# A change to a kernel

A Trainium2 kernel in raw Bass. Each change is traced through the code before it is run; then its result is given, and at the end why.

## The inputs

From the reference program:

~~~python
D_MODEL = 1024
BATCH = 1
SEQ = 1024
DEPTH = 1
N_Q_HEADS = 8
N_KV_HEADS = 2
HEAD_DIM = 64
Q_GROUP = N_Q_HEADS // N_KV_HEADS
ATTN_WIDTH = N_Q_HEADS * HEAD_DIM
KV_WIDTH = N_KV_HEADS * HEAD_DIM
WINDOW = 128
BLOCK = 128
N_BUCKETS = 32
MAX_DISTANCE = 128
NEG_INF = -1e30
SSM_WIDTH = D_MODEL // 2
SSM_GROUP = 16
SSM_GROUPS = SSM_WIDTH // SSM_GROUP
SSM_STATE = 64
DT_MIN = 1e-3
DT_MAX = 1e-1
N_BRANCHES = 2
D_FF = 4 * D_MODEL
IN_WIDTH = ATTN_WIDTH + 2 * KV_WIDTH + SSM_WIDTH + N_BRANCHES * D_MODEL
SPLITS = (ATTN_WIDTH, ATTN_WIDTH + KV_WIDTH, ATTN_WIDTH + 2 * KV_WIDTH,
          ATTN_WIDTH + 2 * KV_WIDTH + SSM_WIDTH, ATTN_WIDTH + 2 * KV_WIDTH + SSM_WIDTH + D_MODEL)
RMS_EPS = 1e-6
CHUNK = 128
A_GROUPS = 8
A_WIDTH = 512
A_HEAD = A_WIDTH // A_GROUPS
B_WIDTH = 512
CONV_WIDTH = 3
C_WIDTH = 512
POOL_WINDOWS = (2, 4, 8, 16)
C_GROUP = C_WIDTH // len(POOL_WINDOWS)
IN_TOTAL = 3 * A_WIDTH + 4 * B_WIDTH + 2 * C_WIDTH + 3 * D_MODEL
LN_EPS = 1e-5
def setup_inputs(seed=0):
    out = dict(first_inputs(seed))
    for name, value in second_inputs(seed + 1).items():
        if name != "x":
            out[name + "_2"] = value
    return out
def setup_inputs(seed=0):
    import zlib
    import numpy as np
    out = dict(_drawn_inputs(seed))
    spreads = {}
    factors = {'sinks': 6.553, 'lam_re': 8.0}
    for name, (base, spread) in spreads.items():
        noise = np.random.default_rng([zlib.crc32(name.encode()), seed]).standard_normal(out[name].shape)
        drawn = base * np.exp(spread * noise) if base else spread * noise
        out[name] = __import__('jax').numpy.asarray(drawn.astype(out[name].dtype))
    for name, factor in factors.items():
        out[name] = (out[name] * factor).astype(out[name].dtype)
    return out
~~~

## The kernel

This version passes the check below. Parts that the changes do not touch are left out, as marked.

~~~python
import concourse.bass as bass
from concourse import mybir
from contextlib import ExitStack
import numpy as np
P = 128
SEQ, D = 1024, 1024
KD = D // P
MT = SEQ // P
HEADS, KV, HD = 8, 2, 64
BUCKETS, WINDOW, MAXD = 32, 128, 128
G, C, NS = 32, 16, 64
TAU = 8
# ... lines 13 to 15 left out
KW = W4 // P
FF = 4096
FCH = FF // W4
# ... lines 19 to 27 left out
START, KOF = {}, []
for _name, _n, _k in STAGES:
    START[_name] = len(KOF)
# ... lines 31 to 36 left out
NT = len(KOF)
# ... lines 38 to 52 left out
def hybrid_kernel(nc, io, out):
# ... lines 54 to 58 left out
    with ctx:
# ... lines 60 to 63 left out
        def sem(name):
            return ctx.enter_context(nc.semaphore(name))
# ... lines 66 to 68 left out
        WH = at("WH", [P, 2, KD, P], 16, f32r)
        WL = at("WL", [P, 2, KD, P], 24, f32r)
        vec = at("vec", [P, 448], 32)
        RA = at("RA", [P, SEQ], 34)
        RP = at("RP", [P, SEQ], 38)
        ACC = at("ACC", [P, SEQ], 42)
        S = at("S", [P, 2, SEQ], 46)
        ident = at("ident", [P, P], 54)
        ones = at("ones", [P, P], 54.5)
        small = at("small", [P, 256], 55)
        XH, XL = at("XH", [P, KD, SEQ], 56, f32r), at("XL", [P, KD, SEQ], 88, f32r)
        XT = at("XT", [P, KD, SEQ], 120)
        xtok = at("xtok", [P, MT, D], 152)
        q, k_, v = at("q", [P, 4, SEQ], 120), at("k", [P, SEQ], 136), at("v", [P, MT, P], 140)
# ... lines 83 to 92 left out
        U = at("U", [P, G, CH], 88)
# ... lines 94 to 119 left out
        F = at("F", [P, KD, SEQ], 56)
        YH, YL = at("YH", [P, KD, SEQ], 88, f32r), at("YL", [P, KD, SEQ], 120, f32r)
        xr1 = at("xr1", [P, 3, SEQ], 152)
        HH, HL = at("HH", [P, KW, SEQ], 152, f32r), at("HL", [P, KW, SEQ], 168, f32r)
        xr2 = at("xr2", [P, 3, SEQ], 184)
        V2 = at("V2", [P, MT, W4], 56)
# ... lines 126 to 129 left out
        M = at("M", [P, KD, SEQ], 56)
# ... lines 131 to 134 left out
        WOH, WOL = at("WOH", [P, KD, D], 88, f32r), at("WOL", [P, KD, D], 120, f32r)
        NH, NL = at("NH", [P, KD, SEQ], 152, f32r), at("NL", [P, KD, SEQ], 56, f32r)
# ... lines 137 to 145 left out
        ms, rtok = column(KD), column(KD)
# ... lines 147 to 150 left out
        acc = [ctx.enter_context(nc.psum_tensor(f"acc{i}", [P, 1024], f32)) for i in range(2)]
        aux = [ctx.enter_context(nc.psum_tensor(f"aux{i}", [P, 1024], f32)) for i in range(2)]
        x_scr = [dram(f"x_scr{i}", [D, SEQ]) for i in range(3)]
# ... lines 154 to 157 left out
        w_hi, w_lo, tile_done = sem("w_hi"), sem("w_lo"), sem("tile_done")
# ... lines 159 to 163 left out
        xh_ready, xl_ready = sem("xh_ready"), sem("xl_ready")
        sq_ready, sq_added = sem("sq_ready"), sem("sq_added")
        mean_ready, ms_ready, rtok_ready = sem("mean_ready"), sem("ms_ready"), sem("rtok_ready")
        rdg_ready, rb_ready, r_ready = sem("rdiag_ready"), sem("rb_ready"), sem("r_ready")
        x_out = sem("residual_stored")
# ... lines 169 to 187 left out
        m_sum, mh_ready, ml_ready = sem("m_sum"), sem("mh_ready"), sem("ml_ready")
        ya_done, ys_done = sem("ya_done"), sem("ys_done")
        f_out = sem("f_evicted")
        f_scaled, x_added = sem("f_scaled"), sem("x_added")
# ... lines 192 to 198 stand in the diff
        bh, bl = sem("branch_hi"), sem("branch_lo")
        mg_s, mg_g, mg_y, mg_m = sem("mg_scaled"), sem("mg_gate"), sem("mg_product"), sem("mg_added")
        b1, b2, b3, b4, b5, b6 = [sem(f"b_step{i}") for i in range(6)]
        c1, c2, c3 = sem("c_scaled"), sem("c_silu"), sem("c_mixed")
        nh, nl, wo_hi, wo_lo = sem("nh_ready"), sem("nl_ready"), sem("wo_hi"), sem("wo_lo")
# ... lines 204 to 208 left out
        def row(t, f):
            return t[:, f, :] if isinstance(f, int) else t[:, ds(f, 1), :].rearrange("p o n -> p (o n)")
# ... lines 211 to 221 left out
        def first_turn(i):
            return isinstance(i, int) and i == 0
        def ev(T0):
            return evicted[T0 % 2]
        def ev_wait(eng, T0, per=0, i=0):
            eng.wait_ge(evicted[T0 % 2], plus(T0 // 2 + 1, per // 2, i))
        @block.sync
        def _(sp):
            def panel(p0, src, kb, per=0, i=0):
                if p0 >= 2:
                    sp.wait_ge(w_lo, plus(2 * (p0 - 1), 2 * per, i))
                sp.dma_start(raw[:, p0 % 2, 0:kb, :], src).then_inc(w_in_s[p0 % 2], 16)
            def cols(w, c, n=2 * P):
                return w[:, :, ds(c, n)] if not isinstance(c, int) else w[:, :, c:c + n]
            w1 = io["w_in"].rearrange("o (k p) n -> p (o k) n", p=P)
            w2 = io["w_in_2"].rearrange("o (k p) n -> p (o k) n", p=P)
# ... lines 238 to 244 stand in the diff
                            for a in range(2):
                                sp.dma_start(raw[:, pp, :, j * P + a * HD:j * P + (a + 1) * HD],
                                             qw[a, 2 * pp + j]).then_inc(w_in_s[pp], 16)
            panel(START["kv"] // 2, cols(w1, 512), 8)
            G0 = 512 + 2 * P + W4
            def gate_panels(i):
                for h in range(2):
                    panel(START["gate1"] // 2 + h, cols(w1, plus(G0 + h * 256, 512, i)), 8, 2, i)
# ... lines 253 to 256 left out
            sp.wait_ge(tile_done, START["u"] + 4)
# ... lines 258 to 263 left out
            with nc.allow_non_contiguous_dma("small parameters"):
                for n in range(2):
                    sp.wait_ge(u_out[n], 32)
                for g2 in range(2):
                    dst = slice(g2 * NS, (g2 + 1) * NS)
# ... lines 269 to 275 left out
                for g2 in range(2):
                    dst = slice(g2 * NS, (g2 + 1) * NS)
# ... lines 278 to 324 left out
            def residual(j, src, ring):
                sp.wait_ge(x_out, 16 * 8 * (j + 1))
                for f in range(KD):
                    n = 8 * j + f
                    if f >= 3:
                        sp.wait_ge(x_added, n - 2)
                    sp.dma_start(ring[:, f % 3, :], row(src.rearrange("(f p) t -> p f t", p=P), f)
                                 ).then_inc(xr_in[f % 3], 16)
# ... lines 333 to 336 left out
            def ff_panels(c):
                for h in range(1 if c == 0 else 0, 2):
                    panel(START["ff"] // 2 + h, cols(wf1, plus(256 * h, 512, c)), 8, 6, c)
                for h in range(4):
                    src = wf2[:, ds(c * KW, KW), 256 * h:256 * (h + 1)] if not isinstance(c, int) else \
# ... lines 342 to 348 left out
            sp.wait_ge(tile_done, START["v2"])
# ... lines 350 to 408 left out
        def _(act):
# ... lines 410 to 412 left out
            def hi(T0, per=0, i=0):
                if T0 >= NT:
                    return
                act.wait_ge(w_in_s[(T0 // 2) % 2], plus(w_count(T0), per // 4 * 16, i))
                if T0 >= 2:
                    act.wait_ge(tile_done, plus(T0 - 1, per, i))
                kb = KOF[T0]
                nc.scalar.activation(WH[:, T0 % 2, 0:kb, :],
                                     raw[:, (T0 // 2) % 2, 0:kb, (T0 % 2) * P:(T0 % 2 + 1) * P], ACT.Copy
                                     ).then_inc(w_hi, 1)
# ... lines 423 to 436 left out
            for m in range(0, MT, 2):
                act.wait_ge(xt_ready, m + 1)
                nc.scalar.activation(XT[:, :, m * P:(m + 1) * P], aux[0][:].rearrange("p (k t) -> p k t", k=KD),
                                     ACT.Copy).then_inc(xt_a, 1)
            hi(0)
            act.wait_ge(b_row, 1)
            nc.scalar.activation(brow[:], aux[1][0:HEADS, 0:ROWLEN], ACT.Copy).then_inc(b_rowsb, 1)
            act.wait_ge(b_rowsb, 1)
            act.dma_start(b_scr, brow[:].rearrange("h (o m) -> h o m", o=1).to_broadcast([HEADS, P, ROWLEN])
# ... lines 446 to 449 left out
            def square(src, f, n):
                if 8 * n + f >= 2:
                    act.wait_ge(sq_added, 8 * n + f - 1)
                nc.scalar.activation(S[:, f % 2, :], src[:, f, :], ACT.Square).then_inc(sq_ready, 1)
            def split_input(src, dst, gain, scr, j, n):
                for f in range(KD):
                    if j:
# ... lines 457 to 471 stand in the diff
                    nc.scalar.activation(gst[:, t % 2, :], S[:, t % 2, :], ACT.Sigmoid).then_inc(g_post, 1)
                    act.wait_ge(g_post, plus(t + 1, 4, i))
                    gd = g_scr.rearrange("(f p) t -> p f t", p=P)
                    act.dma_start(row(gd, plus(t, 4, i)), gst[:, t % 2, :]).then_inc(g_out[t % 2], 16)
            repeat(act, 4, gates)
            for t in range(4):
                if t < 3:
                    hi(START["u"] + t + 1)
                ev_wait(act, START["u"] + t)
                act.dma_start(u_scr[t * P:(t + 1) * P, :], ust[:, t % 2, :]).then_inc(u_out[t % 2], 16)
            units = [(n, g) for n in range(MT) for g in range(KV)]
            def exps(u):
                n, g = units[u]
                lo = P if n == 0 else 0
                act.wait_ge(nm_ready, u + 1)
                c = 4 * (u % 2)
                for j in range(4):
                    nc.scalar.activation(prob[:, u % 2, j, lo:], prob[:, u % 2, j, lo:], ACT.Exp,
# ... lines 490 to 510 left out
            for b in range(4):
                act.wait_ge(et_ready, b + 1)
                dst = (ETr, ETi)[b // 2]
# ... lines 514 to 536 left out
            def merge1(i):
                for t in range(4):
                    T0 = START["merge1"] + t
                    hi_next(T0, 4, i)
                    if t >= 2:
                        act.wait_ge(m_sum, plus(t - 1, 2, i))
                        nc.scalar.activation(row(MH, plus(t - 2, 2, i)), S[:, t % 2, :], ACT.Copy).then_inc(mh_ready, 1)
            repeat(act, 4, merge1)
            for t in range(8):
                T = START["wout"] + t
                hi(T + 1)
                ev_wait(act, T)
                square(F, t, 1)
            split_input(F, YH, g_pre2, x_scr[1], 1, 2)
            def ff(c):
                for t in range(12):
                    T0 = START["ff"] + t
                    hi_next(T0, 12, c)
                    if t < 4:
                        act.wait_ge(tile_done, plus(T0 + 1, 12, c))
                        if t >= 2 or not first_turn(c):
                            act.wait_ge(hl, plus(t - 1, 4, c))
# ... lines 559 to 582 stand in the diff
                else:
                    if t >= 6:
                        act.wait_ge(yA, t - 5)
                    nc.scalar.activation(Gb[t % 2][:], S[:, t % 2, :], ACT.Silu).then_inc(uA, 1)
            for t in range(KW):
                act.wait_ge(sg_mul, t + 1)
                nc.scalar.activation(BH[:, t, :], S[:, t % 2, :], ACT.Copy).then_inc(bh, 1)
            def merge2(stage, n):
                def turn(i):
                    for t in range(4):
                        T0 = START[stage] + t
                        hi_next(T0, 4, i)
                        if t < 2:
                            ev_wait(act, T0, 4, i)
# ... lines 597 to 599 left out
            for t in range(16):
                T = START["bx"] + t
                hi(T + 1)
                if t >= 12:
                    j = t - 12
                    ev_wait(act, T)
                    nc.scalar.activation(Gb[j % 2][:], S[:, j % 2, :], ACT.Silu).then_inc(b6, 1)
                    act.wait_ge(b4, j + 1)
                    nc.scalar.activation(BH[:, j, :], Y[:, j, :], ACT.Copy).then_inc(bh, 1)
            merge2("bmerge", 1)
            for t in range(12):
                T = START["cx"] + t
                hi(T + 1)
                if t < 4:
                    act.wait_ge(c1, t + 1)
                    nc.scalar.activation(BH[:, t, :], Gb[t % 2][:], ACT.Copy).then_inc(bh, 1)
                elif t < 8:
                    ev_wait(act, T)
                    nc.scalar.activation(Y[:, t - 4, :], S[:, t % 2, :], ACT.Silu).then_inc(c2, 1)
                else:
                    ev_wait(act, T)
                    nc.scalar.activation(BH[:, t - 8, :], S[:, t % 2, :], ACT.Copy).then_inc(bh, 1)
            merge2("cmerge", 2)
            for i in range(4):
# ... lines 624 to 634 stand in the diff
                    act.wait_ge(fsum, m)
                nc.scalar.activation(Gb[0][:], acc[m % 2][:], ACT.Square, accum_out=ss[:, m:m + 1]).then_inc(fsum, 1)
        @block.vector
        def _(dve):
            chain = [0]
            def link(ins):
                chain[0] += 1
                ins.then_inc(dchain, 1)
                dve.wait_ge(dchain, chain[0])
            TT, TS, STT = nc.vector.tensor_tensor, nc.vector.tensor_scalar, nc.vector.scalar_tensor_tensor
            def lo(T0, per=0, i=0):
                if T0 >= NT:
                    return
                dve.wait_ge(w_hi, plus(T0 + 1, per, i))
                kb = KOF[T0]
                TT(WL[:, T0 % 2, 0:kb, :], raw[:, (T0 // 2) % 2, 0:kb, (T0 % 2) * P:(T0 % 2 + 1) * P],
                   WH[:, T0 % 2, 0:kb, :].bitcast(f32), ALU.subtract).then_inc(w_lo, 1)
            def lo_next(T0, per, i):
                lo(T0 + 1 + per * i) if isinstance(i, int) else lo(T0 + 1, per, i)
            def done(T0, per=0, i=0):
                dve.wait_ge(tile_done, plus(T0 + 1, per, i))
# ... lines 656 to 658 left out
            for m in range(1, MT, 2):
                dve.wait_ge(xt_ready, m + 1)
                nc.vector.tensor_copy(XT[:, :, m * P:(m + 1) * P],
                                      aux[1][:].rearrange("p (k t) -> p k t", k=KD)).then_inc(xt_d, 1)
            lo(0)
            dve.wait_ge(c_in, 144)
            dve.wait_ge(id_in, 16)
            dve.wait_ge(xt_a, 4)
            dve.wait_ge(xt_d, 4)
            def split_tile(src, dh, dl, gain, f, j):
# ... lines 669 to 702 stand in the diff
            repeat(dve, 4, gates)
            for t in range(4):
                T = START["u"] + t
                if t < 3:
                    lo(T + 1)
# ... lines 708 to 710 left out
                TT(unperm(ust[:, t % 2, :]), perm(acc[T % 2][:]), perm(RA[:]), ALU.mult).then_inc(ev(T), 1)
            units = [(n, g) for n in range(MT) for g in range(KV)]
            dve.wait_ge(b_in, 16)
            dve.wait_ge(g_post, 16)
            def soft(u):
# ... lines 716 to 722 left out
                STT(L, acc[u % 2][:].rearrange("p (j s) -> p j s", j=4)[:, :, lo_:], HD ** -0.5,
                    bias[:, 4 * g:4 * g + 4, lo_:], ALU.mult, ALU.add).then_inc(s_read, 1)
# ... lines 725 to 730 left out
            for u, (n, g) in enumerate(units):
# ... lines 732 to 743 left out
                sl = (slice(None), slice(2 * g, 2 * g + 2), slice(n * P, (n + 1) * P))
# ... lines 745 to 812 left out
            for n in range(2):
                for t in range(4):
                    dve.wait_ge(ct_ready, 4 * n + 4)
                    src = aux[n][:].rearrange("p (t a b c) -> p t a b c", t=8, a=4, b=2)
                    dst = (Cr, Ci)[n]
# ... lines 818 to 875 left out
            for h in range(2):
                sl = slice(1024 * h, 1024 * (h + 1))
# ... lines 878 to 914 left out
            def merge1(i):
                for t in range(4):
# ... lines 917 to 920 left out
                    if t < 2:
                        if not first_turn(i):
                            dve.wait_ge(ml_ready, plus(t - 1, 2, i))
                        TT(S[:, t, :], acc[T0 % 2][:], gin[:, t, :], ALU.mult).then_inc(ev(T0), 1)
                    else:
                        if not first_turn(i):
                            dve.wait_ge(m_sum, plus(t - 3, 2, i))
                        gt = (ACC, RP)[t % 2]
                        TT(gt[:], acc[T0 % 2][:], gin[:, t, :], ALU.mult).then_inc(ev(T0), 1)
                        ev_wait(dve, T0, 4, i)
                        ev_wait(dve, T0 - 2, 4, i)
                        TT(S[:, t % 2, :], S[:, t % 2, :], gt[:], ALU.add).then_inc(m_sum, 1)
                        dve.wait_ge(mh_ready, plus(t - 1, 2, i))
                        f = plus(t - 2, 2, i)
                        TT(row(ML, f), S[:, t % 2, :], row(MH, f).bitcast(f32), ALU.subtract).then_inc(ml_ready, 1)
            repeat(dve, 4, merge1)
            for t in range(8):
                T = START["wout"] + t
# ... lines 939 to 944 stand in the diff
                    if f < KD:
# ... lines 946 to 956 stand in the diff
                    lo_next(T0, 12, c)
                    done(T0, 12, c)
                    if t < 4:
                        ev_wait(dve, T0, 12, c)
                        TT(S[:, t % 2, :], S[:, t % 2, :], S[:, t % 2, :], ALU.mult).then_inc(hsq, 1)
                        dve.wait_ge(hh, plus(t + 1, 4, c))
                        TT(HL[:, t, :], S[:, t % 2, :], HH[:, t, :].bitcast(f32), ALU.subtract).then_inc(hl, 1)
                    else:
                        f = t - 4
                        if first_turn(c):
# ... lines 967 to 994 stand in the diff
                dve.wait_ge(ln_r, t + 1)
                link(TS(vt, vt, ag[:, 0:1], lnr, ALU.subtract, ALU.mult))
# ... lines 997 to 1003 stand in the diff
                    dve.wait_ge(uA, t + 1)
                    TT(Y[:, t - 4, :], Y[:, t - 4, :], Gb[t % 2][:], ALU.mult).then_inc(yA, 1)
            for t in range(KW):
# ... lines 1007 to 1010 left out
                TT(S[:, t % 2, :].rearrange("p (n t) -> p n t", n=MT), aux[t % 2][:].rearrange("p (n t) -> p n t", n=MT),
                   bsb[:, t:t + 1, :].to_broadcast([P, MT, P]), ALU.add).then_inc(sg_add, 1)
# ... lines 1013 to 1016 left out
                TT(BL[:, t, :], S[:, t % 2, :], BH[:, t, :].bitcast(f32), ALU.subtract).then_inc(bl, 1)
            def merge2(stage, n):
                def turn(i):
                    for t in range(4):
# ... lines 1021 to 1023 left out
                        if t < 2:
                            if not first_turn(i):
# ... lines 1026 to 1069 left out
            for t in range(12):
# ... lines 1071 to 1074 left out
                if t < 4:
# ... lines 1076 to 1083 left out
                    src, shift, n = X0, 1, 0
                    while shift < w:
                        dst = S[:, n % 2, :]
                        link(TT(dst[:, shift:], src[:, shift:], src[:, :SEQ - shift], ALU.add))
                        link(nc.vector.tensor_copy(dst[:, :shift], src[:, :shift]))
                        src, shift, n = dst, 2 * shift, n + 1
                    link(TT(src[:, 0:16], src[:, 0:16], cnt[:, j, :], ALU.mult))
                    STT(Gb[j % 2][:], src, 1.0 / w, X0, ALU.mult, ALU.subtract).then_inc(c1, 1)
                    dve.wait_ge(bh, 8 + j + 1)
                    TT(BL[:, j, :], Gb[j % 2][:], BH[:, j, :].bitcast(f32), ALU.subtract).then_inc(bl, 1)
                elif t < 8:
# ... lines 1095 to 1098 left out
                    TT(S[:, t % 2, :], acc[T % 2][:], RA[:], ALU.mult).then_inc(ev(T), 1)
                else:
# ... lines 1101 to 1103 left out
                    STT(S[:, t % 2, :], acc[T % 2][:], psc[:, j:j + 1], Y[:, j, :], ALU.mult, ALU.mult).then_inc(ev(T), 1)
                    dve.wait_ge(bh, 12 + j + 1)
                    TT(BL[:, j, :], S[:, t % 2, :], BH[:, j, :].bitcast(f32), ALU.subtract).then_inc(bl, 1)
            dve.wait_ge(bl, 16)
            merge2("cmerge", 2)
            for i in range(4):
                p0 = NT // 2 + i
                dve.wait_ge(wo_hi, i + 1)
                TT(WOL[:, :, 256 * i:256 * (i + 1)], raw[:, p0 % 2],
                   WOH[:, :, 256 * i:256 * (i + 1)].bitcast(f32), ALU.subtract).then_inc(wo_lo, 1)
                for f in (2 * i, 2 * i + 1):
                    dve.wait_ge(nh, f + 1)
                    TT(NL[:, f, :], M[:, f, :], NH[:, f, :].bitcast(f32), ALU.subtract).then_inc(nl, 1)
            dve.wait_ge(p_in, 16)
            for m in range(MT):
                dve.wait_ge(fsum, m + 1)
                TS(fv[:, m:m + 1], ss[:, m:m + 1], 1.0 / D, RMS_EPS, ALU.mult, ALU.add).then_inc(fv_r, 1)
                dve.wait_ge(fr_r, m + 1)
                if m >= 2:
                    dve.wait_ge(stored[m % 2], 16 * (m // 2))
                STT(S[:, m % 2, :], acc[m % 2][:], fr[:, m:m + 1], fgb[:], ALU.mult, ALU.mult).then_inc(o_done, 1)
        @block.tensor
        def _(pe):
            mm = nc.tensor.matmul
            def begin(T0, per, i):
                pe.wait_ge(w_lo, plus(T0 + 1, per, i))
                if T0 >= 2:
                    pe.wait_ge(evicted[T0 % 2], plus(T0 // 2, per // 2, i))
            def w_tile(T0, xh, xl, per=0, i=0, each=None):
                begin(T0, per, i)
                kb, a, s_ = KOF[T0], acc[T0 % 2], T0 % 2
                for k in range(kb):
                    if each:
                        each(k)
                    for w, x in ((WH, xh), (WH, xl), (WL, xh)):
                        for h in range(2):
                            sl = slice(512 * h, 512 * (h + 1))
# ... lines 1141 to 1161 stand in the diff
                    last = mm(aux[1][:, sl], ones[:], ACC[:, sl], start=True, stop=True)
                last.then_inc(rb_ready, 1)
            pe.wait_ge(id_in, 16)
            for m in range(MT):
# ... lines 1166 to 1168 left out
                for k in range(KD):
                    last = nc.tensor.transpose(aux[m % 2][:, k * P:(k + 1) * P], xtok[:, m, k * P:(k + 1) * P], ident[:])
                last.then_inc(xt_ready, 1)
            pe.wait_ge(bs_in, 32)
            pe.wait_ge(ones_set, 1)
            pe.wait_ge(xt_d, 4)
            mm(aux[1][0:HEADS, 0:ROWLEN], rel[:], bsel[:], start=True, stop=True).then_inc(b_row, 1)
# ... lines 1176 to 1189 stand in the diff
            ev_wait(pe, START["u"] + 2)
            ev_wait(pe, START["u"] + 3)
            def scores(u):
# ... lines 1193 to 1196 left out
                hp = slice(g * HD, (g + 1) * HD)
                for j in range(4):
                    last = mm(acc[u % 2][:, j * 256 + lo_:(j + 1) * 256], q[hp, j, n * P:(n + 1) * P],
                              k_[hp, (n - 1) * P + lo_:(n + 1) * P], start=True, stop=True)
                last.then_inc(s_ready, 1)
            scores(0)
            for u, (n, g) in enumerate(units):
# ... lines 1204 to 1209 left out
                for h in halves:
                    for j in range(4):
                        b = (4 * h + j) * P
                        last = nc.tensor.transpose(aux[0][:, b:b + P], prob[:, u % 2, j, h * P:(h + 1) * P], ident[:])
# ... lines 1214 to 1217 left out
                for j in range(4):
                    for h in halves:
                        last = mm(aux[1][:, j * HD:(j + 1) * HD], probT[:, u % 2, 4 * h + j, :],
# ... lines 1221 to 1225 left out
                for a in range(2):
                    last = nc.tensor.transpose(aux[1][:, 512 + a * P:512 + (a + 1) * P],
# ... lines 1228 to 1236 left out
            for b in range(4):
                src = (M1r, M1i)[b // 2]
                for a in range(8):
                    last = nc.tensor.transpose((acc + aux)[b][:, a * P:(a + 1) * P],
# ... lines 1241 to 1243 left out
            for a in range(PAIRS):
                dst = acc[a // 8][0:32, (a % 8) * P:(a % 8 + 1) * P]
                mm(dst, BBr[:, a].rearrange("p b c -> p (b c)"), FXr[:, a, 0:TAU].rearrange("p t c -> p (t c)"),
                   start=True, stop=False)
                last = mm(dst, BBi[:, a].rearrange("p b c -> p (b c)"), FXi[:, a, 0:TAU].rearrange("p t c -> p (t c)"),
# ... lines 1249 to 1253 left out
            for h in range(2):
                for a in range(8):
                    for g2 in range(2):
                        pp = slice(g2 * NS, (g2 + 1) * NS)
                        for dst, e in ((acc[h], ETr), (aux[h], ETi)):
                            last = mm(dst[pp, a * P:(a + 1) * P], e[:, 8 * h + a, pp], U[:, 2 * (8 * h + a) + g2, :],
# ... lines 1260 to 1263 left out
            for b in range(4):
                buf = (acc + aux)[b]
                for a in range(4):
                    pr = 4 * b + a
                    for g2 in range(2):
                        pp = slice(g2 * NS, (g2 + 1) * NS)
                        dst = buf[:, g2 * 512 + a * P:g2 * 512 + (a + 1) * P]
                        mm(dst, Lm[:, 2 * pr + g2, :], U[:, 2 * pr + g2, :], start=True, stop=False)
                        mm(dst, FXr[pp, pr, 1:].rearrange("p t c -> p (t c)"), Hr[pp, pr, :], start=False, stop=False)
                        last = mm(dst, FXi[pp, pr, 1:].rearrange("p t c -> p (t c)"), Hi[pp, pr, :], start=False, stop=True)
                last.then_inc(yk_ready, 1)
            pe.wait_ge(y_sb, 4)
            w_tile(START["glu"], ZH, ZL, each=lambda k: pe.wait_ge(zl_ready, k + 1))
            for t in range(1, 4):
                w_tile(START["glu"] + t, ZH, ZL)
            def merge1(i):
                for t in range(4):
                    if t == 2 and first_turn(i):
                        pe.wait_ge(z2l, 4)
                    w_tile(START["merge1"] + t, (AOH, Z2H)[t // 2], (AOL, Z2L)[t // 2], 4, i)
            repeat(pe, 4, merge1)
# ... lines 1285 to 1310 stand in the diff
                    pe.wait_ge(sg_add, t - 1)
                for n in range(MT):
                    for h in range(2):
                        g = 2 * t + h
                        last = mm(aux[t % 2][h * 64:(h + 1) * 64, n * P:(n + 1) * P], V2[:, n, g * 64:(g + 1) * 64],
                                  wst[:, g, :], start=True, stop=True)
                last.then_inc(sg_ready, 1)
            def merge2(stage, n):
                def turn(i):
                    for t in range(4):
                        w_tile(START[stage] + t, (YH, BH)[t // 2], (YL, BL)[t // 2], 4, i,
                               each=(lambda k: pe.wait_ge(bl, n + k + 1)) if t == 2 and first_turn(i) else None)
                repeat(pe, 4, turn)
            merge2("amerge", 0)
            for t in range(16):
                w_tile(START["bx"] + t, YH, YL)
            merge2("bmerge", 4)
            for t in range(8):
                w_tile(START["cx"] + t, YH, YL)
            for t in range(4):
                pe.wait_ge(bl, 12)
                w_tile(START["pool"] + t, BH[:, t:t + 1, :], BL[:, t:t + 1, :])
# ... lines 1333 to 1337 left out
            for m in range(MT):
# ... lines 1339 to 1342 left out
                for h in range(2):
                    sl = slice(512 * h, 512 * (h + 1))
                    for k in range(KD):
                        for w, x in ((WOH, NH), (WOL, NH), (WOH, NL)):
                            last = mm(acc[m % 2][:, sl], x[:, k, tk], w[:, k, sl], start=(k == 0 and w is WOH and x is NH),
                                      stop=(k == KD - 1 and x is NL))
                        if k == 0:
                            for f in range(4 * h, 4 * h + 4):
                                mm(acc[m % 2][:, f * P:(f + 1) * P], xr3[:, m % 3, f, :], ident[:], start=False, stop=False)
                last.then_inc(ot_ready, 1)
        @block.gpsimd
        def _(pool):
            TT = nc.gpsimd.tensor_tensor
            nc.gpsimd.memset(rel[BUCKETS:BUCKETS + 1, :], NEG).then_inc(ones_set, 1)
            def add_square(n, f):
                pool.wait_ge(sq_ready, 8 * n + f + 1)
                if f == 0:
                    if n:
                        pool.wait_ge(rb_ready, n)
                    nc.gpsimd.tensor_copy(ACC[:], S[:, 0, :]).then_inc(sq_added, 1)
                else:
                    pool.wait_ge(sq_added, 8 * n + f)
                    TT(ACC[:], ACC[:], S[:, f % 2, :], ALU.add).then_inc(sq_added, 1)
            def rsqrt(n):
# ... lines 1367 to 1397 stand in the diff
                                    ).then_inc(ws_m, 1)
            for t in range(MT):
                pool.wait_ge(ln_var, t + 1)
                TT(lnr, lnv, half_neg[:, 0:1], ALU.pow).then_inc(ln_r, 1)
                if t >= 4:
                    pass
            def merge2(stage, n):
                def turn(i):
                    for t in (2, 3):
                        ev_wait(pool, START[stage] + t, 4, i)
                        f = plus(t - 2, 2, i)
                        if n:
                            pool.wait_ge(mg_m, plus(8 * (n - 1) + t - 1, 2, i))
                            TT(row(M, f), row(M, f), S[:, t % 2, :], ALU.add).then_inc(mg_m, 1)
                        else:
                            nc.gpsimd.tensor_copy(row(M, f), S[:, t % 2, :]).then_inc(mg_m, 1)
# ... lines 1414 to 1417 left out
            for m in range(MT):
# ... lines 1419 to 1440 left out
~~~

## The check

Each version is built for the chip and then run in the instruction-level simulator with its race detector on. The run must end, and the outputs must be finite and agree with the reference within bounds. A version can fail by a data race, a semaphore race, a deadlock, NaN or inf, wrong values, a read of memory that it has not written, or a refusal by the build. The simulator fills memory that was never written with NaN and refuses most reads of bytes that still belong to an earlier tile.

## Change 1, to the kernel above

~~~diff
--- before.py
+++ after.py
@@ -192,7 +192,7 @@
         xr_in = [sem(f"xr{i}_loaded") for i in range(3)]
         f_zero, f_added, f_final = sem("f_zero"), sem("f_added"), sem("f_final")
         relu_done, hsq, hh, hl = sem("relu_done"), sem("hidden_squared"), sem("hidden_hi"), sem("hidden_lo")
-        v2_done, v2_gelu, ln_var, ln_r, ln_done = sem("v2_done"), sem("v2_gelu"), sem("ln_var"), sem("ln_r"), sem("ln_done")
+        vt_ready, v_copied, v2_gelu, vt2_ready, v2_copied, ln_var, ln_r, ln_done = sem("vt_ready"), sem("v_copied"), sem("v2_gelu"), sem("vt2_ready"), sem("v2_copied"), sem("ln_var"), sem("ln_r"), sem("ln_done")
         p2_in, ws_t, ws_c, ws_m = sem("p2_loaded"), sem("ws_t"), sem("ws_copied"), sem("ws_masked")
         sA, uA, gA, yA = sem("a_scaled"), sem("a_gelu"), sem("a_silu"), sem("a_product")
         sg_ready, sg_add, sg_mul = sem("sg_ready"), sem("sg_added"), sem("sg_mul")
@@ -238,7 +238,7 @@
             xt_ = io["x"].rearrange("b (m p) d -> p (b m) d", p=P)
             for m in range(MT):
                 sp.dma_start(xtok[:, m, :], xt_[:, m, :]).then_inc(x_in[m], 16)
-                if m == 3:
+                if m == MT - 1:
                     qw = io["w_in"][:, :, 0:512].rearrange("o (k p) (a j d) -> a j p (o k) d", p=P, a=2, d=HD)
                     for pp in range(2):
                         for j in range(2):
@@ -457,15 +457,24 @@
                         act.wait_ge(x_added, 8 * (j - 1) + f + 1)
                     nc.scalar.activation(dst[:, f, :], src[:, f, :], ACT.Copy, scale=gain[:, f:f + 1]
                                          ).then_inc(xh_ready, 1)
-                    square(src, f, n)
-                    act.dma_start(scr[f * P:(f + 1) * P, :], src[:, f, :]).then_inc(x_out, 16)
+                    if j:
+                        square(src, f, n)
+                        act.dma_start(scr[f * P:(f + 1) * P, :], src[:, f, :]).then_inc(x_out, 16)
             split_input(XT, XH, g_pre1, x_scr[0], 0, 0)
-            for T in range(START["q"], START["gate1"]):
+            hi(1)
+            for f in range(KD):
+                square(XT, f, 0)
+                act.dma_start(x_scr[0][f * P:(f + 1) * P, :], XT[:, f, :]).then_inc(x_out, 16)
+            for T in range(1, START["gate1"]):
                 hi(T + 1)
             def gates(i):
                 for t in range(4):
                     T0 = START["gate1"] + t
                     hi_next(T0, 4, i)
+                    if t == 0 and first_turn(i):
+                        act.wait_ge(vt_ready, 1)
+                        nc.scalar.activation(v[:], aux[0][:].rearrange("p (m n) -> p m n", m=MT), ACT.Copy
+                                             ).then_inc(v_copied, 1)
                     ev_wait(act, T0, 4, i)
                     if t >= 2 or not first_turn(i):
                         act.wait_ge(g_out[t % 2], plus(16 * (t // 2), 32, i))
@@ -559,24 +568,35 @@
                         nc.scalar.activation(S[:, t % 2, :], acc[T0 % 2][:], ACT.Relu).then_inc(ev(T0), 1)
                         act.wait_ge(hsq, plus(t + 1, 4, c))
                         nc.scalar.activation(HH[:, t, :], S[:, t % 2, :], ACT.Copy).then_inc(hh, 1)
+                    elif isinstance(c, int) and c == FCH - 1:
+                        act.wait_ge(f_final, t - 3)
+                        if t == 4:
+                            act.wait_ge(hl, 4 * FCH)
+                        square(F, t - 4, 3)
             act.wait_ge(sq_added, 24)
             repeat(act, FCH, ff)
-            for f in range(KD):
-                act.wait_ge(f_final, f + 1)
-                square(F, f, 3)
             split_input(F, YH, g_pre3, x_scr[2], 2, 4)
+            hi(START["v2"] + 1)
+            def v2_copy(t):
+                act.wait_ge(vt2_ready, t + 1)
+                nc.scalar.activation(V2[:, :, t * P:(t + 1) * P], aux[t % 2][:].rearrange("p (m n) -> p m n", m=MT),
+                                     ACT.Copy).then_inc(v2_copied, 1)
             for t in range(4):
                 T = START["v2"] + t
-                hi(T + 1)
-            ev_wait(act, START["v2"] + 2)
-            ev_wait(act, START["v2"] + 3)
-            for m in range(MT):
-                nc.scalar.activation(V2[:, m, :], V2[:, m, :], ACT.Gelu_apprx_tanh).then_inc(v2_gelu, 1)
+                if t != 0:
+                    hi(T + 1)
+                ev_wait(act, T)
+                nc.scalar.activation(S[:, t % 2, :], S[:, t % 2, :], ACT.Gelu_apprx_tanh).then_inc(v2_gelu, 1)
+                if t >= 1:
+                    v2_copy(t - 1)
+            hi(START["au"] + 1)
+            v2_copy(3)
             act.wait_ge(ws_t, 1)
             nc.scalar.activation(wst[:], aux[0][:].rearrange("p (g t) -> p g t", g=8), ACT.Copy).then_inc(ws_c, 1)
             for t in range(8):
                 T = START["au"] + t
-                hi(T + 1)
+                if t:
+                    hi(T + 1)
                 ev_wait(act, T)
                 if t < 4:
                     nc.scalar.activation(Y[:, t, :], S[:, t % 2, :], ACT.Gelu_apprx_tanh).then_inc(uA, 1)
@@ -624,11 +644,12 @@
                 p0 = NT // 2 + i
                 act.wait_ge(w_in_s[p0 % 2], 16 * (4 + p0 // 2))
                 if i == 0:
-                    act.wait_ge(tile_done, NT)
+                    act.wait_ge(tile_done, NT - 2)
                 nc.scalar.activation(WOH[:, :, 256 * i:256 * (i + 1)], raw[:, p0 % 2], ACT.Copy).then_inc(wo_hi, 1)
-                for f in (2 * i, 2 * i + 1):
-                    act.wait_ge(mg_m, 24)
-                    nc.scalar.activation(NH[:, f, :], M[:, f, :], ACT.Copy).then_inc(nh, 1)
+            act.wait_ge(tile_done, NT)
+            for f in range(KD):
+                act.wait_ge(mg_m, 16 + f + 1 if f == KD - 1 else 23)
+                nc.scalar.activation(NH[:, f, :], M[:, f, :], ACT.Copy).then_inc(nh, 1)
             for m in range(MT):
                 act.wait_ge(ot_ready, m + 1)
                 if m >= 1:
@@ -669,34 +690,49 @@
                 dve.wait_ge(xh_ready, 8 * j + f + 1)
                 STT(dl[:, f, :], src[:, f, :], gain[:, f:f + 1], dh[:, f, :].bitcast(f32), ALU.mult, ALU.subtract
                     ).then_inc(xl_ready, 1)
-            def rms(n, dst):
+            def rms_mean(n):
                 dve.wait_ge(mean_ready, n + 1)
                 TS(ms, aux[0][:, 0:KD], RMS_EPS, None, ALU.add).then_inc(ms_ready, 1)
+            def rms_diag(n):
                 dve.wait_ge(rtok_ready, n + 1)
                 TT(ACC[:].rearrange("p (a b) -> p a b", a=MT), ident[:].rearrange("p (o b) -> p o b", o=1).to_broadcast([P, MT, P]),
                    rtok.rearrange("p (a o) -> p a o", o=1).to_broadcast([P, MT, P]), ALU.mult).then_inc(rdg_ready, 1)
+            def rms_spread(n, dst):
                 dve.wait_ge(rb_ready, n + 1)
                 link(nc.vector.tensor_copy(dst[:], aux[1][:]))
+            def rms(n, dst):
+                rms_mean(n)
+                rms_diag(n)
+                rms_spread(n, dst)
+            def add_square(n, f):
+                dve.wait_ge(sq_ready, 8 * n + f + 1)
+                if f == 0:
+                    nc.vector.tensor_copy(ACC[:], S[:, 0, :]).then_inc(sq_added, 1)
+                else:
+                    dve.wait_ge(sq_added, 8 * n + f)
+                    TT(ACC[:], ACC[:], S[:, f % 2, :], ALU.add).then_inc(sq_added, 1)
             for f in range(KD):
                 split_tile(XT, XH, XL, g_pre1, f, 0)
+            lo(1)
+            for f in range(KD):
+                add_square(0, f)
             rms(0, RA)
             dve.wait_ge(x_out, 16 * 8)
             dve.wait_ge(sq_added, 8)
             dve.wait_ge(xl_ready, 8)
             for T in range(START["q"], START["gate1"]):
-                lo(T + 1)
+                if T:
+                    lo(T + 1)
                 done(T)
-                if T < 5:
-                    TT(q[:, T, :] if T < 4 else k_[:], acc[T % 2][:], RA[:], ALU.mult).then_inc(ev(T), 1)
-                else:
-                    TT(v[:], acc[T % 2][:].rearrange("p (m n) -> p m n", m=MT),
-                       rtok.rearrange("p (a o) -> p a o", o=1).to_broadcast([P, MT, P]), ALU.mult
-                       ).then_inc(ev(T), 1)
+                TT(q[:, T, :] if T < 4 else k_[:] if T == 4 else S[:, 1, :], acc[T % 2][:], RA[:], ALU.mult
+                   ).then_inc(ev(T), 1)
             def gates(i):
                 for t in range(4):
                     T0 = START["gate1"] + t
                     lo_next(T0, 4, i)
                     done(T0, 4, i)
+                    if t == 1 and first_turn(i):
+                        dve.wait_ge(vt_ready, 1)
                     if t >= 2 or not first_turn(i):
                         dve.wait_ge(g_post, plus(t - 1, 4, i))
                     TT(S[:, t % 2, :], acc[T0 % 2][:], RA[:], ALU.mult).then_inc(ev(T0), 1)
@@ -939,6 +975,11 @@
                 lo(T + 1)
                 done(T)
                 nc.vector.tensor_copy(F[:, t, :], acc[T % 2][:]).then_inc(ev(T), 1)
+                if t == 0:
+                    dve.wait_ge(rb_ready, 1)
+                if t:
+                    add_square(1, t - 1)
+            add_square(1, 7)
             def post_norm(n, j, gpost, gpre):
                 rms(n, RP)
                 for f in range(KD + 1):
@@ -946,11 +987,13 @@
                         STT(F[:, f, :], F[:, f, :], gpost[:, f:f + 1], RP[:], ALU.mult, ALU.mult).then_inc(f_scaled, 1)
                     if f >= 1:
                         split_tile(F, YH, YL, gpre, f - 1, j)
+                    if f < KD:
+                        dve.wait_ge(f_scaled, 8 * (j - 1) + f + 1)
+                        dve.wait_ge(xr_in[f % 3], 16 * ((j - 1) * (2 if f % 3 == 2 else 3) + f // 3 + 1))
+                        TT(F[:, f, :], F[:, f, :], (xr1, xr2)[j - 1][:, f % 3, :], ALU.add).then_inc(x_added, 1)
             ev_wait(dve, START["wout"] + 6)
             ev_wait(dve, START["wout"] + 7)
             post_norm(1, 1, g_post1, g_pre2)
-            rms(2, RA)
-            link(TT(RA[:], RA[:], RA[:], ALU.mult))
             def ff(c):
                 for t in range(12):
                     T0 = START["ff"] + t
@@ -967,28 +1010,41 @@
                             dve.wait_ge(f_zero, 1)
                         ev_wait(dve, T0 - 12, 12, c)
                         TT(F[:, f, :], F[:, f, :], acc[T0 % 2][:], ALU.add).then_inc(ev(T0), 1)
+                        if first_turn(c) and t == 4:
+                            rms_mean(2)
+                        if first_turn(c) and t == 5:
+                            rms_diag(2)
+                        if first_turn(c) and t == 6:
+                            rms_spread(2, RA)
+                            link(TT(RA[:], RA[:], RA[:], ALU.mult))
                         if isinstance(c, int) and c == FCH - 1:
                             ev_wait(dve, T0, 12, c)
                             TT(F[:, f, :], F[:, f, :], RA[:], ALU.mult).then_inc(f_final, 1)
+                            if f:
+                                add_square(3, f - 1)
             repeat(dve, FCH, ff)
+            add_square(3, 7)
             dve.wait_ge(f_final, 8)
             post_norm(3, 2, g_post2, g_pre3)
+            lo(START["v2"] + 1)
             rms(4, RA)
             dve.wait_ge(xl_ready, 24)
             dve.wait_ge(x_out, 16 * 24)
             dve.wait_ge(sq_added, 40)
             for t in range(4):
                 T = START["v2"] + t
-                lo(T + 1)
+                if t:
+                    lo(T + 1)
                 done(T)
-                TT(V2[:, :, t * P:(t + 1) * P], acc[T % 2][:].rearrange("p (m n) -> p m n", m=MT),
-                   rtok.rearrange("p (a o) -> p a o", o=1).to_broadcast([P, MT, P]), ALU.mult).then_inc(ev(T), 1)
+                if t >= 2:
+                    dve.wait_ge(vt2_ready, t - 1)
+                TT(S[:, t % 2, :], acc[T % 2][:], RA[:], ALU.mult).then_inc(ev(T), 1)
             dve.wait_ge(p2_in, 16 * 6)
             for t in range(8):
                 T = START["au"] + t
                 lo(T + 1)
                 vt = V2[:, t, :]
-                dve.wait_ge(v2_gelu, t + 1)
+                dve.wait_ge(v2_copied, 4)
                 link(nc.vector.bn_stats(bn, vt))
                 link(nc.vector.bn_aggr(ag, bn))
                 TS(lnv, ag[:, 1:2], LN_EPS, None, ALU.add).then_inc(ln_var, 1)
@@ -997,7 +1053,9 @@
                 link(TT(vt, vt, lng[:], ALU.mult))
                 TT(vt, vt, lnb[:], ALU.add).then_inc(ln_done, 1)
                 done(T)
-                if t >= 2:
+                if t < 2:
+                    dve.wait_ge(vt2_ready, t + 3)
+                else:
                     dve.wait_ge(uA, t - 1)
                 TT(S[:, t % 2, :], acc[T % 2][:], RA[:], ALU.mult).then_inc(ev(T), 1)
                 if t >= 4:
@@ -1141,21 +1199,12 @@
                             last = mm(a[:, sl], w[:, s_, k, :], x[:, k, sl], start=(k == 0 and w is WH and x is xh),
                                       stop=(k == kb - 1 and w is WL))
                 last.then_inc(tile_done, 1)
-            def token_tile(T0, xh, xl):
-                begin(T0, 0, 0)
-                a, s_ = acc[T0 % 2], T0 % 2
-                for m in range(MT):
-                    sl = slice(m * P, (m + 1) * P)
-                    for k in range(KD):
-                        for w, x in ((WH, xh), (WH, xl), (WL, xh)):
-                            last = mm(a[:, sl], x[:, k, sl], w[:, s_, k, :], start=(k == 0 and w is WH and x is xh),
-                                      stop=(k == KD - 1 and w is WL))
-                last.then_inc(tile_done, 1)
-            def norm(n):
+            def norm_mean(n):
                 pe.wait_ge(sq_added, 8 * (n + 1))
                 for m in range(MT):
                     last = mm(aux[0][:, m:m + 1], ACC[:, m * P:(m + 1) * P], one_col, start=True, stop=True)
                 last.then_inc(mean_ready, 1)
+            def norm_spread(n):
                 pe.wait_ge(rdg_ready, n + 1)
                 for h in range(2):
                     sl = slice(512 * h, 512 * (h + 1))
@@ -1176,14 +1225,22 @@
             pe.wait_ge(const_set, 3)
             pe.wait_ge(b_rowsb, 1)
             pe.wait_ge(xt_a, 4)
-            norm(0)
             w_tile(0, XH, XL, each=lambda k: pe.wait_ge(xl_ready, k + 1))
-            for T in range(1, START["gate1"]):
-                token_tile(T, XH, XL) if T == 5 else w_tile(T, XH, XL)
+            w_tile(1, XH, XL)
+            norm_mean(0)
+            norm_spread(0)
+            for T in range(2, START["gate1"]):
+                w_tile(T, XH, XL)
             def gates(i):
                 for t in range(4):
                     w_tile(START["gate1"] + t, XH, XL, 4, i)
+                    if t == 0 and first_turn(i):
+                        ev_wait(pe, START["kv"] + 1)
+                        for m in range(MT):
+                            last = nc.tensor.transpose(aux[0][:, m * P:(m + 1) * P], S[:, 1, m * P:(m + 1) * P], ident[:])
+                        last.then_inc(vt_ready, 1)
             repeat(pe, 4, gates)
+            pe.wait_ge(v_copied, 1)
             for t in range(4):
                 w_tile(START["u"] + t, XH, XL)
             units = [(n, g) for n in range(MT) for g in range(KV)]
@@ -1285,26 +1342,49 @@
             w_tile(START["wout"], MH, ML, each=lambda k: pe.wait_ge(ml_ready, k + 1))
             for t in range(1, 8):
                 w_tile(START["wout"] + t, MH, ML)
-            norm(1)
-            norm(2)
+            norm_mean(1)
+            norm_spread(1)
             def ff(c):
                 for t in range(4):
-                    w_tile(START["ff"] + t, YH, YL, 12, c)
+                    w_tile(START["ff"] + t, YH, YL, 12, c, each=(lambda k: pe.wait_ge(xl_ready, 8 + k + 1))
+                           if t == 0 and first_turn(c) else None)
                 for t in range(4, 12):
                     w_tile(START["ff"] + t, HH, HL, 12, c,
                            each=(lambda k: pe.wait_ge(hl, plus(k + 1, 4, c))) if t == 4 else None)
+                    if first_turn(c) and t == 4:
+                        norm_mean(2)
+                    if first_turn(c) and t == 6:
+                        norm_spread(2)
             repeat(pe, FCH, ff)
-            norm(3)
-            norm(4)
-            for t in range(4):
-                token_tile(START["v2"] + t, YH, YL)
+            norm_mean(3)
+            norm_spread(3)
+            def v2_transpose(t):
+                pe.wait_ge(v2_gelu, t + 1)
+                if t >= 2:
+                    pe.wait_ge(v2_copied, t - 1)
+                for m in range(MT):
+                    last = nc.tensor.transpose(aux[t % 2][:, m * P:(m + 1) * P], S[:, t % 2, m * P:(m + 1) * P], ident[:])
+                last.then_inc(vt2_ready, 1)
+            w_tile(START["v2"], YH, YL, each=lambda k: pe.wait_ge(xl_ready, 16 + k + 1))
+            w_tile(START["v2"] + 1, YH, YL)
+            norm_mean(4)
+            norm_spread(4)
+            w_tile(START["v2"] + 2, YH, YL)
+            v2_transpose(0)
+            w_tile(START["v2"] + 3, YH, YL)
+            v2_transpose(1)
+            v2_transpose(2)
+            w_tile(START["au"], YH, YL)
+            v2_transpose(3)
+            pe.wait_ge(v2_copied, 3)
             pe.wait_ge(p2_in, 16 * 6)
             for g in range(8):
                 last = nc.tensor.transpose(aux[0][:, g * P:(g + 1) * P], wsr[:, g, :], ident[:])
             last.then_inc(ws_t, 1)
-            for t in range(8):
+            for t in range(1, 8):
                 w_tile(START["au"] + t, YH, YL)
             pe.wait_ge(ln_done, MT)
+            pe.wait_ge(v2_copied, 4)
             pe.wait_ge(ws_m, 1)
             for t in range(KW):
                 if t >= 2:
@@ -1367,31 +1447,19 @@
                 pool.wait_ge(ms_ready, n + 1)
                 pool.wait_ge(const_set, 2)
                 TT(rtok, ms, half_neg, ALU.pow).then_inc(rtok_ready, 1)
-            for f in range(KD):
-                add_square(0, f)
             rsqrt(0)
             pool.wait_ge(s_ready, 16)
             nc.gpsimd.memset(Lm[:], 0.0).then_inc(l_zero, 1)
+            rsqrt(1)
             for f in range(KD):
-                add_square(1, f)
-            rsqrt(1)
-            def residual(j, n):
-                for f in range(KD + 1):
-                    if f < KD:
-                        pool.wait_ge(f_scaled, 8 * j + f + 1)
-                        pool.wait_ge(xr_in[f % 3], 16 * (3 * j - (j if f % 3 == 2 else 0) + f // 3 + 1))
-                        TT(F[:, f, :], F[:, f, :], (xr1, xr2)[j][:, f % 3, :], ALU.add).then_inc(x_added, 1)
-                    if f >= 1:
-                        add_square(n, f - 1)
-            residual(0, 2)
-            rsqrt(2)
+                add_square(2, f)
             pool.wait_ge(x_out, 16 * 16)
             pool.wait_ge(xl_ready, 16)
             nc.gpsimd.memset(F[:], 0.0).then_inc(f_zero, 1)
+            rsqrt(2)
+            rsqrt(3)
             for f in range(KD):
-                add_square(3, f)
-            rsqrt(3)
-            residual(1, 4)
+                add_square(4, f)
             rsqrt(4)
             pool.wait_ge(ws_c, 1)
             nc.gpsimd.affine_select(wst[:], wst[:], [[0, 8], [1, P]], ALU.is_ge, 0.0, base=0, channel_multiplier=-1
~~~

### Trace

1. The diff, hunk by hunk.
- Semaphores: `v2_done` goes; `vt_ready`, `v_copied`, `vt2_ready`, `v2_copied` come.
- Sync: the q panels load after x tile 7 instead of 3.
- Act start: `hi(1)` before the squares and stores of XT; the hi loop starts at 1.
- Act gates: copies `aux[0]` to `v`.
- Act ff: squares n=3 move into the last turn. Act v2: gelu in S, `v2_copy` from aux to V2, `hi` shifted.
- Act tail: `tile_done` NT-2 for WOH, and the NH copies leave the panel loop.
- DVE: rms split in three; `add_square` for n=0, 1, 3; residual adds; v and V2 evicted to S.
- PE: `token_tile` gone, norms split and moved, transposes of S into aux.
- Pool: keeps `add_square` 2 and 4 and the rsqrts.

2. Start. Act runs `hi(1)` (w_hi 2), then squares; square f≥2 waits sq_added f-1. DVE runs `lo(1)`, then add f on sq_ready f+1. PE runs tiles 0 and 1 (w_lo 1, 2) and `norm_mean(0)` on sq_added 8. DVE skips lo at T=0 and does `lo(2)` at T=1; act's loop starts with `hi(2)`, which needs tile_done 1. No index is skipped or doubled.

3. v. T=5 writes `S[:, 1, :]`; the squares' last read is closed by `dve.wait_ge(sq_added, 8)`. PE runs tile 6, waits evicted[1] at 3 and transposes S1 into `aux[0]`. Is S1 overwritten too early? DVE t=1 has `dve.wait_ge(vt_ready, 1)`. Does act block the PE? `hi(7)` precedes its vt_ready wait, so no. `v` lies at 140 inside XT (120 to 152); DVE waited x_out 128 and xl_ready 8 before evicting, and act inherits that through vt_ready. PE reuses `aux[0]` only after `pe.wait_ge(v_copied, 1)`. The transposed value is channel times RA per token, laid out as `p (m n)`, which is what `v` held.

4. sq_added now has two incrementing engines. Could they mix? Pool n=2 starts on rb_ready 2, which follows sq_added 16. DVE n=3 starts on sq_ready 25, and act passed `act.wait_ge(sq_added, 24)` first. Pool n=4 waits rb_ready 4, after sq_added 32. The phases are ordered. ACC: DVE `add_square(1, 0)` waits rb_ready 1 and sq_ready 9, and act had consumed m_sum before that square, so merge1's reads of ACC are over.

5. Post norm, j=1: f=0 scales and adds (x_added 1); f=1 scales, splits tile 0 on xh_ready 9, which act gives after x_added 1. Middle f=4: xr_in[1] at 16*2, the second load of slot 1. For j=2, f=2 the count is 16*(2+0+1)=48, the same as the old formula. The last trip, f=8, only splits. The ring load n waits x_added n-2. Closed. F is cleared by Pool after x_out 256 and xl_ready 16, with f_zero waited by DVE.

6. ff, first turn. PE t=4 runs `norm_mean(2)`; DVE t=4 reads it after its eviction; Pool's `rsqrt(2)` follows f_zero, which does not depend on DVE's mean. DVE t=5 writes the diagonal to ACC, PE t=6 spreads it, DVE t=6 writes RA. RA is next used in the last turn. Last turn, FCH=8: act t=4 waits f_final 1 and hl 32, then squares F0 into S0. At t=6, square f=2 waits sq_added 25, done by DVE at t=5 after its f_final 2. `hi_next` stands before each wait, so DVE's lo is always fed. Closed.

7. v2. DVE t=0 evicts S0, act gelus it (v2_gelu 1), PE after tile v2+2 transposes to `aux[0]` (vt2_ready 1). Does v2+2 wait on act's `v2_copy(0)`? It needs w_lo from DVE t=1, fed by act's `hi(v2+2)` at t=1, before the copy. Middle: `hi(v2+3)` follows `v2_copy(0)`, already possible. Last: `hi(au)` at t=3 follows `v2_copy(1)`, which needs vt2_ready 2, after tile v2+3; that tile needed only `hi(v2+3)`. `w_tile(au)` then runs and `v2_transpose(3)` gives vt2_ready 4. `aux[0]` for wsr is closed by v2_copied 3, `aux[1]` for sg by v2_copied 4. DVE au t=0, 1 wait vt2_ready 3, 4 before overwriting S0, S1.

8. Tail, memory. WOH (88) overlays YH. Is YH still read at tile_done NT-2? The last two cmerge tiles are t=2, 3, which use `(YH, BH)[t // 2]`, so BH. The YH tiles are done. NH at 152 still waits for NT. BH's address is left out.

9. Tail, order. Act now does, for i=0..3, `act.wait_ge(w_in_s[p0 % 2], 16 * (4 + p0 // 2))` and WOH, and only then the NH copies that give `nh`. DVE's loop is not in the diff. At i=0 it waits wo_hi 1, writes WOL from `raw[:, p0 % 2]` (wo_lo 1), then in the same trip does `dve.wait_ge(nh, f + 1)` for f=0 and 1. So DVE stops at nh 1 with wo_lo at 1.

10. Can act reach NH anyway? i=0 and i=1 use the two raw slots. i=2 needs the slot of i=0 again, free after wo_lo 1. i=3 needs slot (NT/2+1)%2 reloaded, and its count is 16 above that of i=1, so the fourth load must have landed. That load overwrites the bytes DVE reads for i=1. The sync lines for these panels are left out, but in the race-free kernel the load has to follow that DVE read. The read comes after DVE's waits for nh 1 and 2.

11. The cycle: act i=3 waits for the fourth panel; the panel waits for DVE's i=1 subtraction; DVE waits for nh 1; nh 1 stands behind act's i=3. Before the change, NH 0 and 1 followed WOH 0 immediately, so DVE advanced. PE is no way out, since it increments neither `nh` nor the panel semaphore. Pool's mg_m does not matter, as act never gets there.

12. Weighing. The earlier reorderings of steps 2 to 7 close on their waits. The cycle in step 11 holds on every schedule and depends on the hidden sync lines only in that they protect raw from being overwritten. The forecast is that the kernel stops in the output-projection preparation, with act waiting on `w_in_s` and DVE on `nh`.

Verdict before the run: it deadlocks (chance of passing: 4 in 100).

### Result

The version deadlocked.

~~~text
DeadlockException: Deadlock detected!
simulate(): machine quiescent with 25 timeline(s) still parked — deadlock:
  core 0 I-12356: parked on SemWait { wait: SyncWait { sync_type: semaphore, id: 242, ant_name: Some("nl_ready"), wait_mode: sem_ge_imm, wait_value: Some(8), wait_reg: None }, receive_overhead_ns: 12 }
  core 0 I-13038: parked on SemWait { wait: SyncWait { sync_type: semaphore, id: 247, ant_name: Some("fv"), wait_mode: sem_ge_imm, wait_value: Some(1), wait_reg: None }, receive_overhead_ns: 35 }
  core 0 I-1950: parked on SemWait { wait: SyncWait { sync_type: semaphore, id: 100, ant_name: Some("w_loaded0"), wait_mode: sem_ge_imm, wait_value: Some(1040), wait_reg: None }, receive_overhead_ns: 8 }
[cut]
~~~

## Trying a fix

Step 11 found this cycle. `w_loaded0` at 1040 is 16 * (4 + 61), so p0 is 122, act's i=3; `nl_ready` 8 starves behind it. DVE's WOL subtractions must stop depending on `nh`; splitting its loop supplies that and keeps the change's early WOH.

~~~diff
--- before.py
+++ after.py
@@ -1170,7 +1170,7 @@
                 TT(WOL[:, :, 256 * i:256 * (i + 1)], raw[:, p0 % 2],
                    WOH[:, :, 256 * i:256 * (i + 1)].bitcast(f32), ALU.subtract).then_inc(wo_lo, 1)
-                for f in (2 * i, 2 * i + 1):
-                    dve.wait_ge(nh, f + 1)
-                    TT(NL[:, f, :], M[:, f, :], NH[:, f, :].bitcast(f32), ALU.subtract).then_inc(nl, 1)
+            for f in range(KD):
+                dve.wait_ge(nh, f + 1)
+                TT(NL[:, f, :], M[:, f, :], NH[:, f, :].bitcast(f32), ALU.subtract).then_inc(nl, 1)
             dve.wait_ge(p_in, 16)
             for m in range(MT):
~~~

DVE now needs only `wo_hi` to release each raw slot, so the fourth panel can load, act finishes WOH and reaches the NH copies. Counts stay at `wo_lo` 4 and `nl` 8, and `nl` 8 still implies every WOL write. The remaining risks are a left-out sync wait tied to the old order, and a hidden buffer under NH still read when `mg_m` is 23. Both look unlikely, so a pass is the likely outcome. Chance of passing: 84 in 100.

The patched version passed the check.

The run confirms that moving the NL loop behind the four WOL trips cures the cycle; the patched version was not run on a chip. Act's early WOH and grouped NH copies stay. What is given up is the NL work between the WOL trips. The pass also answers the forecast's two doubts about left-out lines, for the simulator; the wait for `mg_m` 23 was not tested alone.

## Why change 1 failed

When a producer is moved behind a loop that reuses two slots, the consumer that frees those slots must not wait for it before it has freed every slot that the loop still needs. Change 1 moved act's NH copies behind all four WOH panels and left DVE's loop as it was. Before the change, act made two `nh` increments in each trip, so DVE could advance. A chip would hang too, because the semaphore waits themselves are circular; not run.

The trace in hindsight. The forecast was right. Steps 9 to 11 decided it and hold. Step 10's claim that the i=3 count is 16 above that of i=1 recounts as 1040 against 1024. Step 10 rested on the left-out sync lines for when a slot is reloaded; the parked act wait supports that inference. Step 8 left BH's address open, and the patched version passed with the `tile_done` waits as they are. It also passed with the reorderings of steps 2 to 7, so the simulator found no fault in them either. The trace named no second fault, and the run showed none.

To carry over. When one engine's producing instructions are moved behind a loop that reuses double-buffered slots, check every consumer that waits for them inside its own trip before freeing the next slot. Follow every reuse of a slot by number to see whether the slot can still be freed: here the first reuse, i=2, could be served, and the second, i=3, could not.
